# A change to a kernel

A Trainium2 kernel in raw Bass for eight cores. Each change is traced through the code before it is run; then its result is given, and at the end why.

## The inputs

From the reference program:

~~~python
D_MODEL = 1024
BATCH = 16
SEQ = 2048
DEPTH = 1
DEC_BATCH = 16
DEC_SEQ = 64
PAST_LEN = 4096
CHUNK = 64
N_MEM = 256
H_A = 8
DH_A = 64
BAND_CHUNKS = 8
WIN_A = BAND_CHUNKS * CHUNK
REL_CLIP = 128
H_B = 4
DH_B = 64
H_M = 4
DH_M = 128
D_A = H_A * DH_A
D_B = H_B * 2 * DH_B
D_M = H_M * DH_M
N_BRANCH = 3
D_IN = 3 * D_A + 3 * D_B + D_M + N_BRANCH * D_MODEL
D_FF = 2816
CONV_W = 3
Q_BLOCK = 128
EPS = 1e-6
NEG_INF = -1e30
def setup_inputs(seed: int = 0) -> dict:
    key = jax.random.key(seed)
    ks = iter(jax.random.split(key, 40))
    def nrm(shape, scale=1.0):
        return jax.random.normal(next(ks), shape, jnp.float32) * scale
    a_buf = min(WIN_A, PAST_LEN)
    return {
        "x_prompt": nrm((BATCH, SEQ, D_MODEL)),
        "x_sample": nrm((DEC_BATCH, DEC_SEQ, D_MODEL)),
        "mem_prompt": nrm((BATCH, N_MEM, D_MODEL)),
        "cache_a_k": nrm((DEPTH, DEC_BATCH, a_buf, H_A, DH_A)),
        "cache_a_v": nrm((DEPTH, DEC_BATCH, a_buf, H_A, DH_A)),
        "cache_b_k": nrm((DEPTH, DEC_BATCH, PAST_LEN, H_B, 2 * DH_B)),
        "cache_b_v": nrm((DEPTH, DEC_BATCH, PAST_LEN, H_B, 2 * DH_B)),
        "cache_mem_k": nrm((DEPTH, DEC_BATCH, N_MEM, H_M, DH_M)),
        "cache_mem_v": nrm((DEPTH, DEC_BATCH, N_MEM, H_M, DH_M)),
        "state_ffn_conv": nrm((DEPTH, DEC_BATCH, CONV_W - 1, D_FF)),
        "g_mix": 1.0 + nrm((DEPTH, D_MODEL), 0.02),
        "w_in": nrm((DEPTH, D_MODEL, D_IN), D_MODEL ** -0.5),
        "b_gate": nrm((DEPTH, N_BRANCH * D_MODEL), 0.02),
        "rel_bias": nrm((DEPTH, H_A, 2 * REL_CLIP + 1), 0.1),
        "lam_q": nrm((DEPTH, 2, DH_B), 0.1),
        "lam_k": nrm((DEPTH, 2, DH_B), 0.1),
        "g_sub": 1.0 + nrm((DEPTH, 2 * DH_B), 0.02),
        "g_mem": 1.0 + nrm((DEPTH, D_MODEL), 0.02),
        "w_mem_kv": nrm((DEPTH, D_MODEL, 2 * D_M), D_MODEL ** -0.5),
        "w_oa": nrm((DEPTH, D_A, D_MODEL), D_A ** -0.5),
        "w_ob": nrm((DEPTH, D_B, D_MODEL), D_B ** -0.5),
        "w_om": nrm((DEPTH, D_M, D_MODEL), D_M ** -0.5),
        "w_out": nrm((DEPTH, D_MODEL, D_MODEL), D_MODEL ** -0.5),
        "g_ffn": 1.0 + nrm((DEPTH, D_MODEL), 0.02),
        "w_up": nrm((DEPTH, D_MODEL, 2 * D_FF), D_MODEL ** -0.5),
        "w_conv": nrm((DEPTH, CONV_W, D_FF), CONV_W ** -0.5),
        "b_conv": nrm((DEPTH, D_FF), 0.02),
        "w_down": nrm((DEPTH, D_FF, D_MODEL), D_FF ** -0.5),
        "g_final": 1.0 + nrm((D_MODEL,), 0.02),
    }
~~~

## The kernel

This version passes the check below. Parts that the changes do not touch are left out, as marked.

~~~python
import functools
import numpy as np
from contextlib import ExitStack
import concourse.bass as bass
import concourse.mybir as mybir
from concourse.bass_utils import run_bass_kernel_spmd
F32 = mybir.dt.float32
BF16 = mybir.dt.bfloat16
AF = mybir.ActivationFunctionType
ALU = mybir.AluOpType
AX = mybir.AxisListType
D = 1024
KD = 8
SEQ = 2048
TS = 512
# ... lines 16 to 31 left out
        self.count = 0
class Values:
# ... lines 34 to 44 left out
    def up(self, name, *events):
        s = self.sema(name)
        s.count += 1
        for ev in events:
            self.events[ev] = (name, s.count)
        return s.handle, 1
# ... lines 51 to 56 left out
    def also(self, name, event):
        self.events[event] = (name, self.sema(name).count)
    def has(self, *event):
        return self.known is not None and event in self.known.events
# ... lines 61 to 64 left out
    def count(self, kind):
# ... lines 66 to 73 left out
    def wait_ge(self, *event):
        if self.values.known is None:
            return
        name, value = self.values.known.events[event]
        if self.passed.get(name, 0) < value:
            self.passed[name] = value
            self.e.wait_ge(self.values.sema(name).handle, value)
# ... lines 81 to 89 left out
def program(nc, es, v):
    pe, act, dve, pool, sp = [Engine(e, v) for e in (nc.tensor, nc.scalar, nc.vector, nc.gpsimd, nc.sync)]
    def din(name, shape):
        return nc.dram_tensor(name, list(shape), F32, kind="ExternalInput").ap()
    def dout(name, shape):
        return nc.dram_tensor(name, list(shape), F32, kind="ExternalOutput").ap()
# ... lines 96 to 112 left out
    pm_k = dout("pm_k", [2, 256, 512]); pm_v = dout("pm_v", [2, 256, 512])
# ... lines 114 to 117 left out
    ident = sb("ident", [128, 128], BF16); identf = sb("identf", [128, 128], F32)
# ... lines 119 to 127 left out
    kbT = sb("kbT", [128, 4, SEQ], BF16); vb = sb("vb", [128, 16, 4, 130], BF16)
    kaT = sb("kaT", [128, 4, 1024], BF16); va = sb("va", [128, 8, 8, 66], BF16)
# ... lines 130 to 133 left out
    omT = sb("omT", [128, 4, TS], BF16)
# ... lines 135 to 152 left out
    SAMPLE = 8
    prompt = lambda n: n < SAMPLE
    ntok = lambda n: TS if prompt(n) else 128
    tiles = lambda n: [(i * 128, 128) for i in range(4)] if prompt(n) else [(0, 64), (64, 64)]
# ... lines 157 to 162 left out
            norms += [("mix", n + 1, i) for i in range(len(tiles(n + 1)))]
# ... lines 164 to 209 left out
    def bank(key):
        return ps[v.of("gemm", key) % 7]
# ... lines 212 to 216 left out
        kind, n, i = key[0], key[1], key[2]
# ... lines 218 to 224 left out
    def t_norm(kind, n, i, tsz):
# ... lines 226 to 230 left out
        for k in range(KD):
            m = pe.e.transpose(out=psT[:, k * 128:k * 128 + tsz], in_=xn[0:tsz, u % 2, k * 128:(k + 1) * 128],
                               identity=ident[0:tsz, 0:tsz])
        m.then_inc(*v.up("pe_tr", ("tr", u)))
    ahead = [(n, i) for n in range(1, 9) for i in range(len(tiles(n)))]
    ahead_no = {key: k for k, key in enumerate(ahead)}
    def x_rows(kind, n, i):
        if kind == "mix" and n:
# ... lines 239 to 241 left out
    def s_ahead(n, i):
        k = ahead_no[(n, i)]
        if k >= 3:
            pn, pi = ahead[k - 3]
            sp.wait_ge("xn", norm_no[("mix", pn, pi)])
# ... lines 247 to 250 left out
        c0, tsz = tiles(n)[i]
        src = xp[n // 4, (n % 4) * TS + c0:(n % 4) * TS + c0 + tsz, :] if prompt(n) else xs[i, :, :]
        sp.e.dma_start(out=x_rows("mix", n, i)[0:tsz, :], in_=src).then_inc(*v.up_dma("ahead%d" % (k % 3), ("xin", "mix", n, i)))
    def a_stats(kind, n, i, tsz):
        u = norm_no[(kind, n, i)]
        r = stat[0:tsz, u % 32:u % 32 + 1]
        if kind in ("mix", "mem"):
# ... lines 258 to 270 left out
    def a_hT(kind, n, i, c0, tsz):
        u = norm_no[(kind, n, i)]
        if by_act(i):
            act.wait_ge("tr", u)
            act.e.activation(out=hT[:, :, c0:c0 + tsz], in_=psT.rearrange("p (k c) -> p k c", k=KD)[:, :, 0:tsz],
                             func=AF.Copy).then_inc(*v.up("a_hT", ("hT", u), ("bank7", v.of("bank7", ("norm", u)))))
    def d_xn(kind, n, i, tsz):
# ... lines 278 to 280 left out
        g = {"mix": 0, "ffn": 1, "mem": 2}[kind]
# ... lines 282 to 285 left out
    def d_hT(kind, n, i, c0, tsz):
        u = norm_no[(kind, n, i)]
        if not by_act(i):
            dve.wait_ge("tr", u)
            dve.e.tensor_copy(out=hT[:, :, c0:c0 + tsz], in_=psT.rearrange("p (k c) -> p k c", k=KD)[:, :, 0:tsz]
                              ).then_inc(*v.up("d_hT", ("hT", u), ("bank7", v.of("bank7", ("norm", u)))))
    def t_wait_hT(kind, n):
        for i in range(4 if kind == "mem" else len(tiles(n))):
            pe.wait_ge("hT", norm_no[(kind, n, i)])
    def a_stage(key, bk, tsz, ncol, dst):
        s = v.of("stg", key)
        if by_act(key[2]):
            act.wait_ge("full", key)
            if s >= 3:
                act.wait_ge("stored", s - 3)
                if v.has("vcopy", s - 3):
                    act.wait_ge("vcopy", s - 3)
            act.e.activation(out=stg[0:tsz, s % 3, 0:ncol], in_=bk[0:tsz, 0:ncol], func=AF.Copy
                             ).then_inc(*v.up("a_stg", ("stg", s), ("ev", key), freed(key)))
        act.wait_ge("stg", s)
        act.e.dma_start(out=dst, in_=stg[0:tsz, s % 3, 0:ncol]).then_inc(*v.up_dma("stored%d" % (s % 3), ("stored", s)))
    def d_stage(key, bk, tsz, ncol):
        s = v.of("stg", key)
        if not by_act(key[2]):
            dve.wait_ge("full", key)
            if s >= 3:
                dve.wait_ge("stored", s - 3)
                if v.has("vcopy", s - 3):
                    dve.wait_ge("vcopy", s - 3)
            dve.e.tensor_copy(out=stg[0:tsz, s % 3, 0:ncol], in_=bk[0:tsz, 0:ncol]
                              ).then_inc(*v.up("d_stg", ("stg", s), ("ev", key), freed(key)))
# ... lines 317 to 320 left out
    def t_fm(key, wv, c0, K, rhs, ncols, kpart=128):
# ... lines 322 to 325 left out
    def t_tm(key, lhs, tsz, wv, ncol, K, waits=None):
# ... lines 327 to 337 left out
    def t_mem():
# ... lines 339 to 345 left out
        for i in range(4):
            v.number("stg", ("tmk", 0, i))
            t_tm(("tmk", 0, i), lambda k: hT[:, k, i * 128:(i + 1) * 128], 128, wv, 512, KD)
        t_slot_done(("mem", 0), ("mem", 0))
        t_slot(("mem", 0), ("mem", 1))
        wv = wview(("mem", 0), ("mem", 1), 0, KD, 512)
        for i in range(4):
# ... lines 353 to 358 stand in the diff
            a_hT("mem", 0, i, i * 128, 128)
        for c in (0, 2):
# ... lines 361 to 369 stand in the diff
            d_hT("mem", 0, i, i * 128, 128)
        for c in (1, 3):
# ... lines 372 to 380 stand in the diff
                             ).then_inc(*v.up_dma("xin%d" % i, ("xin", "mem", 0, i)))
        for n, key in loads[0:NRING]:
            p_cast(n, key)
        pool.wait_ge("xn", norm_no[("mem", 0, 3)])
# ... lines 385 to 388 left out
        for i in range(4):
            p_copy(("tmv", 0, i), mv[:, i, :, 0:128], 128)
        p_cast(*loads[4])
    def p_load_x(n, i):
        c0, tsz = tiles(n)[i]
        src = xp[n // 4, (n % 4) * TS + c0:(n % 4) * TS + c0 + tsz, :] if prompt(n) else xs[i, :, :]
        if n == 0:
            pool.wait_ge("xn", norm_no[("mem", 0, i)])
        else:
            pool.wait_ge("stored_y", n - 1, i)
# ... lines 399 to 407 stand in the diff
    def q_half(kind, c, r):
        return q_rows(kind, c)[r:r + 64, :, r:r + 64]
    def v_new(kind, bb):
        return va[0:64, {"va": 0, "vb": 2}[kind] + bb, :, :].rearrange("p h d -> p (h d)")[:, 0:520].rearrange("p (h d) -> p h d", d=130)
    def tm_dram(kind, n, i):
        if not prompt(n):
            return {"tka": sa_k, "tva": sa_v}[kind][i, 448:512, :] if kind in ("tka", "tva") else {"tkb": sb_k, "tvb": sb_v}[kind][i, :, :]
        b, r = n // 4, (n % 4) * TS + i * 128
        if kind in ("tka", "tva"):
            return {"tka": pa_k, "tva": pa_v}[kind][b, i * 128:(i + 1) * 128, :]
        return {"tkb": pb_k, "tvb": pb_v}[kind][b, r:r + 128, :]
    def proj_parts(n):
        out = []
        for kind, g in PROJ[:4] if runs_late(n) else PROJ:
            fm = kind in ("ka", "kb", "qa", "qb", "qm")
            tm = kind in ("kb", "va", "vb") or (kind == "ka" and (last_t(n) or not prompt(n)))
            out.append((kind, g, fm, tm))
        return out
    def t_proj(n):
        t_wait_hT("mix", n)
        for kind, g, fm, tm in proj_parts(n):
# ... lines 429 to 433 left out
            if tm:
                for i, (c0, tsz) in enumerate(tiles(n)):
# ... lines 436 to 440 left out
    def a_proj(n):
        for kind, g, fm, tm in proj_parts(n):
            if fm:
                for c in (0, 2):
                    act.wait_ge("full", (kind, n, c))
                    if not prompt(n) and kind in ("qa", "qb"):
                        for r in (0, 64):
                            m = act.e.activation(out=q_half(kind, c, r), in_=bank((kind, n, c))[r:r + 64, 0:128].rearrange("p (b q) -> p b q", b=2), func=AF.Copy)
                        m.then_inc(*v.up("a_ev", ("ev", (kind, n, c)), freed((kind, n, c))))
                        continue
                    act.e.activation(out=fm_dst(kind, n, c), in_=bank((kind, n, c))[:, 0:ntok(n)], func=AF.Copy
                                     ).then_inc(*v.up("a_ev", ("ev", (kind, n, c)), freed((kind, n, c))))
            if tm:
                for i, (c0, tsz) in enumerate(tiles(n)):
                    key = ("t" + kind, n, i)
                    if staged(key):
                        a_stage(key, bank(key), tsz, 512, tm_dram("t" + kind, n, i))
                    elif by_act(i):
                        act.wait_ge("full", key)
                        act.e.activation(out=va[:, (4 * n + i) % 8, :, 0:64], in_=bank(key).rearrange("p (h d) -> p h d", h=8), func=AF.Copy
                                         ).then_inc(*v.up("a_ev", ("vrow", key), freed(key)))
    def d_proj(n):
        for kind, g, fm, tm in proj_parts(n):
            if fm:
                for c in (1, 3):
                    dve.wait_ge("full", (kind, n, c))
                    if not prompt(n) and kind in ("qa", "qb"):
                        for r in (0, 64):
                            m = dve.e.tensor_copy(out=q_half(kind, c, r), in_=bank((kind, n, c))[r:r + 64, 0:128].rearrange("p (b q) -> p b q", b=2))
                        m.then_inc(*v.up("d_ev", ("ev", (kind, n, c)), freed((kind, n, c))))
                        continue
                    dve.e.tensor_copy(out=fm_dst(kind, n, c), in_=bank((kind, n, c))[:, 0:ntok(n)]
                                      ).then_inc(*v.up("d_ev", ("ev", (kind, n, c)), freed((kind, n, c))))
            if tm:
                for i, (c0, tsz) in enumerate(tiles(n)):
                    key = ("t" + kind, n, i)
                    if staged(key):
                        d_stage(key, bank(key), tsz, 512)
                    elif not by_act(i):
                        dve.wait_ge("full", key)
                        dve.e.tensor_copy(out=va[:, (4 * n + i) % 8, :, 0:64], in_=bank(key).rearrange("p (h d) -> p h d", h=8)
                                          ).then_inc(*v.up("d_ev", ("vrow", key), freed(key)))
# ... lines 483 to 490 stand in the diff
            m.then_inc(*v.up("p_set", ("q_zero",)))
        for kind in ("vb",) if prompt(n) else ("vb", "va"):
            for i, (c0, tsz) in enumerate(tiles(n)):
                key = ("t" + kind, n, i)
                if prompt(n):
                    dst = vb[:, (4 * n + i) % 16, :, 0:128]
# ... lines 497 to 504 left out
    def items(n):
        t, out = n % 4, []
        for h in range(4):
            out.append(("M", h, 0, 0, 0, TS, h, True, True))
        for h in range(4):
            ks = [(4 * t + j, 128 * j) for j in range(4)] + [(kt, 0) for kt in range(4 * t)]
            for x, (kt, q0) in enumerate(ks):
                out.append(("B", h, kt, 0, q0, TS, 4 + h, x == 0, x == len(ks) - 1))
        for c in range(4):
            js = [j for j in (4, 5, 6, 7, 3, 2, 1, 0) if 4 * t - 4 + j >= 0]
            for x, j in enumerate(js):
                q0, q1 = (0, 128 * (j + 1)) if j <= 3 else (128 * (j - 4), TS)
                out.append(("A", c, 4 * t - 4 + j, j, q0, q1, 8 + c, x == 0, x == len(js) - 1))
        return out
    UNITS = [("M", h) for h in range(4)] + [("B", h) for h in range(4)] + [("A", c) for c in range(4)]
    def ends(its):
        return {it[6]: i for i, it in enumerate(its) if it[8]}
    def at(its, i, late):
        return [u for u, last in ends(its).items() if last + (late if isinstance(late, int) else late[UNITS[u][0]]) == i]
    TURN = {"A": 3, "B": 6, "M": 3}
    def diag(it, n):
        return it[0] == "B" and it[2] >= 4 * (n % 4)
    def o_block(kind, i, x):
        if kind == "A":
# ... lines 529 to 532 left out
    O_BANKS = {"A": 2, "B": 3, "M": 2}
    def o_bank(n, u, b):
        return ps[4 + v.of("obank", (n, u, b)) % 3]
    def late(n):
        rows = [("tka", i) for i in range(4)] if last_t(n) else []
        return [("ka", c) for c in range(4)] + rows + [("tva", i) for i in range(4)] + [("qa", c) for c in range(4)]
    @functools.lru_cache(None)
    def bank7_plan(n):
        its = items(n)
# ... lines 542 to 566 left out
    def runs_late(n):
        return prompt(n) and n > 0
# ... lines 569 to 591 left out
    def d_late(n, kind, j):
        dve.wait_ge("late", kind, n, j)
        free = ("bank7", v.of("bank7", (kind, n, j)))
        if last_t(n) and kind in ("tka", "tva"):
# ... lines 596 to 600 left out
        if kind == "tva":
            dve.e.tensor_copy(out=va[:, (4 * n + j) % 8, :, 0:64], in_=ps[7].rearrange("p (h d) -> p h d", h=8)
                              ).then_inc(*v.up("d_late", ("vrow", (kind, n, j)), free))
        elif kind in ("ka", "qa"):
            dve.e.tensor_copy(out=fm_dst(kind, n, j), in_=ps[7][:, :]).then_inc(*v.up("d_late", ("ev", (kind, n, j)), free))
    def p_late(n, kind, j):
        if last_t(n) and kind in ("tka", "tva"):
# ... lines 608 to 610 left out
    def t_qk(n, its, i):
        kind, h, kt, j, q0, q1, u, first, last = its[i]
# ... lines 613 to 619 left out
        else:
            if first:
                pe.wait_ge("ev", ("qa" if kind == "A" else "qb", n, h))
                if kind == "A":
                    pe.wait_ge("ev", ("ka", n, h))
            for x in range(2):
                r = slice(64 * x, 64 * x + 64)
                kT = kaT[r, h, (kt % 8) * 128:(kt % 8) * 128 + 128] if kind == "A" else kbT[r, h, kt * 128:(kt + 1) * 128]
                m = pe.e.matmul(ps[s + x][:, q0:q1], lhsT=kT, rhs=U[r, h + (0 if kind == "A" else 4), q0:q1], start=True, stop=True)
        m.then_inc(*v.up("pe_qk", ("qk", n, i)))
    def t_pv(n, its, i, opened):
        kind, h, kt, j, q0, q1, u, first, last = its[i]
# ... lines 632 to 639 left out
        for qt in range(q0 // 128, q1 // 128):
            for x in range(2):
# ... lines 642 to 645 left out
                vv = {"A": lambda: va[:, kt % 8, 2 * h + x, 0:65], "B": lambda: vb[:, kt, h, 0:129], "M": lambda: mv[:, 2 * (n // 4) + x, h, 0:129]}[kind]()
# ... lines 647 to 681 left out
    def a_exp(n, its, i):
        kind, h, kt, j, q0, q1, u, first, last = its[i]
# ... lines 684 to 689 left out
        own = [("p", n, i)] if kind == "M" or kind == "B" and not diag(its[i], n) else []
        if kind != "B":
            act.e.activation(out=p(q0, q1), in_=sc(q0, q1), func=AF.Exp, scale=0.125 if kind == "A" else float(128 ** -0.5)
# ... lines 693 to 697 left out
        c0, bias = (max(q0, 256), biasB0[:, 1, o:o + 1]) if h == 0 else (q0, biasB[:, h, o:o + 1])
        act.e.activation(out=p(c0, TS), in_=sc(c0, TS), func=AF.Exp, bias=bias, scale=0.125
                         ).then_inc(*v.up("a_exp", ("exp", n, i), *own))
    def a_attn(n):
        its = items(n)
        for i in range(len(its) + 6):
            if i < len(its):
                a_exp(n, its, i)
            for u in at(its, i, 5):
                if UNITS[u][0] == "B":
# ... lines 708 to 712 left out
    def d_mask(n, its, i):
        kind, h, kt, j, q0, q1, u, first, last = its[i]
# ... lines 715 to 720 left out
        elif kind == "A" and j >= 3:
# ... lines 722 to 725 left out
    def d_norm(n, u):
        kind, h = UNITS[u]
# ... lines 728 to 732 left out
        if kind != "B":
            wd, ch = (65, 2) if kind == "A" else (129, 1)
# ... lines 735 to 744 left out
        on = wk[:, 0:2, :].rearrange("p a c -> p (a c)").rearrange("p (e d) -> p e d", d=128)
# ... lines 746 to 772 left out
    def d_attn(n):
        its = items(n)
        if n:
            dve.wait_ge("ffn", n - 1, NFF - 1)
        for i in range(len(its) + 12):
# ... lines 778 to 781 left out
            for u in at(its, i, 3):
                if UNITS[u][0] == "B":
                    d_ssq_b(n, u)
            for u in at(its, i, 5):
                if UNITS[u][0] == "B":
                    d_sub_b(n, u)
            for what, u in emptied(n, i):
# ... lines 789 to 792 left out
                dst = (omT, obT, oaT)[u // 4][:, u % 4, :]
                dve.e.tensor_copy(out=dst, in_=psT[:, 0:512]).then_inc(*v.up("d_oT", ("oT", n, u), ("bank7", v.of("bank7", ("ot", n, u)))))
    def p_attn(n):
        its = items(n)
        for i, (kind, h, kt, j, q0, q1, u, first, last) in enumerate(its):
# ... lines 798 to 800 left out
            if kind == "A" and j < 3:
# ... lines 802 to 804 left out
            if kind == "B" and last:
# ... lines 806 to 810 left out
    SUNITS = [("B", 0), ("B", 1), ("A", 0), ("A", 1), ("M", 0), ("M", 1)]
    CACHED = {"A": 4, "B": 32, "M": 2}
    STILES = [(su, j) for su, (kind, bb) in enumerate(SUNITS) for j in range(CACHED[kind] + (kind != "M"))]
    new_keys = lambda su, j: j == CACHED[SUNITS[su][0]]
# ... lines 815 to 822 stand in the diff
    rows_s = lambda su: 64 if SUNITS[su][0] == "M" else 128
    pS = lambda w: pT[:, w % 4, 0, :]
# ... lines 825 to 844 stand in the diff
            return
        q = cache_no[STILES[i]]
        pe.wait_ge("kin", q // 2)
        if q % 2 == 0:
            w = v.number("bank7", ("sk", q))
            pe.wait_ge("bank7", w - 1)
# ... lines 851 to 857 stand in the diff
            return
        (su, j), (kind, bb) = STILES[i], SUNITS[STILES[i][0]]
        if i >= 2:
# ... lines 861 to 867 stand in the diff
            kT = lambda h: kTt[:, q % 2, h * 128:(h + 1) * 128]
        wd = 64 if kind == "M" else 128
        for h in range(4):
            rhs = U[:, 8 + h, bb * 64:bb * 64 + 64] if kind == "M" else q_rows("qa" if kind == "A" else "qb", h)[:, bb, :]
            m = pe.e.matmul(sbank(i)[0:nk, h * wd:(h + 1) * wd], lhsT=kT(h), rhs=rhs, start=True, stop=True, skip_group_check=True)
        m.then_inc(*v.up("pe_qk", ("sqk", i), *([] if new_keys(su, j) else [("kuse", q)])))
    def t_s_pv(i):
        (su, j), (kind, bb) = STILES[i], SUNITS[STILES[i][0]]
        w, M, first, last = v.number("pT", ("s", i)), rows_s(su), j == 0, i == S_END[su]
        if first and su >= 2:
            pe.wait_ge("s_out", su - 2)
        if new_keys(su, j):
            nk, vv = 64, v_new({"A": "va", "B": "vb"}[kind], bb)
# ... lines 881 to 887 stand in the diff
            m = pe.e.matmul(obank_s(su, h // 2)[0:M, (h % 2) * 129:(h % 2) * 129 + 129], lhsT=pS(w)[0:nk, h * M:(h + 1) * M], rhs=vv[0:nk, h, 0:129],
                            start=first and h % 2 == 0, stop=last, skip_group_check=True)
        m.then_inc(*v.up("pe_pv", ("pfree", w), *([] if new_keys(su, j) else [("vuse", q)]), *([("so", su)] if last else [])))
    def t_s_maps(su):
        pe.wait_ge("s_on", su)
        pe.e.matmul(obank_s(su, 0)[0:64, :], lhsT=foldf[:, :], rhs=wk[:, su % 2, :], start=True, stop=True).then_inc(*v.up("pe_maps", ("s_maps", su)))
    def t_s_turn(su):
        kind, bb = SUNITS[su]
        pe.wait_ge("s_rows", su)
        if kind == "A":
            for c in range(4):
                m = pe.e.matmul(obank_s(su, 1)[:, c * 64:(c + 1) * 64], lhsT=onorm[:, 0, c, :], rhs=fold[:, :], start=True, stop=True, skip_group_check=True)
        else:
            for h in range(4):
                m = pe.e.transpose(out=obank_s(su, 1).bitcast(BF16)[:, h * 64:(h + 1) * 64], in_=onorm[0:64, 1, h, :], identity=ident[0:64, 0:64])
# ... lines 903 to 905 left out
    def t_sample():
        all_free()
        for kind in ("ka", "kb", "qa", "qb", "qm"):
# ... lines 909 to 914 left out
        for i in range(len(STILES) + 4):
# ... lines 916 to 919 left out
            for su in behind(i, {"B": 2}):
                t_s_maps(su)
            for su in behind(i, {"A": 2, "M": 2, "B": 5}):
# ... lines 923 to 926 left out
    def a_s_exp(i):
        (su, j), (kind, bb) = STILES[i], SUNITS[STILES[i][0]]
# ... lines 929 to 931 left out
        own = [("sp", i)] if not new_keys(su, j) and (kind, j) != ("A", 3) else []
        if kind == "B":
# ... lines 934 to 952 left out
    def a_sample():
        for i in range(len(STILES) + 4):
            if i < len(STILES):
                a_s_exp(i)
            for su in behind(i, {"B": 3}):
                a_s_rms(su)
    def d_s_kT(i):
# ... lines 960 to 965 left out
        dve.e.tensor_copy(out=kTt[:, q % 2, :], in_=tbank(q)[:, 0:512]
                          ).then_inc(*v.up("d_kT", ("kT", q), *([("bank7", v.of("bank7", ("sk", q)))] if q % 2 == 0 else [])))
    def d_s_mask(i):
        (su, j), (kind, bb) = STILES[i], SUNITS[STILES[i][0]]
        p = pS(v.of("pT", ("s", i)))
        if kind == "A" and j >= 3:
# ... lines 972 to 975 left out
        elif kind == "B" and new_keys(su, j):
# ... lines 977 to 981 left out
    def d_s_norm(su):
        (kind, bb), M = SUNITS[su], rows_s(su)
# ... lines 984 to 991 left out
        if kind == "B":
# ... lines 993 to 999 left out
        if kind == "A":
            if bb:
# ... lines 1002 to 1006 left out
        else:
            dve.wait_ge("s_turned", 1 if bb == 0 else su - 1)
# ... lines 1009 to 1019 left out
    def d_s_out(su):
        kind, bb = SUNITS[su]
        bk = obank_s(su, 1) if kind == "A" else obank_s(su, 1).bitcast(BF16)
        dst = {"A": oaT, "B": obT, "M": omT}[kind][:, :, bb * 64:bb * 64 + 64]
        dve.wait_ge("s_turned", su)
        dve.e.tensor_copy(out=dst, in_=bk[:, 0:256].rearrange("p (c q) -> p c q", c=4)).then_inc(*v.up("d_oT", ("s_out", su)))
    def d_sample():
# ... lines 1027 to 1033 left out
        for i in range(len(STILES) + 7):
# ... lines 1035 to 1037 left out
            for su in behind(i, {"A": 1, "B": 1, "M": 1}):
                d_s_norm(su)
            for su in behind(i, {"B": 4}):
                d_s_sub(su)
            for su in behind(i, {"A": 3, "M": 3, "B": 6}):
                d_s_out(su)
    def p_sample():
        for p in range(NHELD // 2, len(cached) // 2):
            p_kv(p)
    def t_merge(n):
        c = ntok(n)
        for f in range(8):
            key = ("mg", f)
            t_slot(n, key)
            if f == 0 and prompt(n):
# ... lines 1053 to 1059 left out
            t_fm(("om", n, f), wview(n, key, 1024, 4, 128), 0, 4, lambda k: omT[:, k, 0:c], c)
            for bb in range(3):
                t_fm(("gt", n, f, bb), wview(n, key, 1536, KD, 384), bb * 128, KD, lambda k: hT[:, k, 0:c], c)
# ... lines 1063 to 1066 left out
        for i, (c0, tsz) in enumerate(tiles(n)):
# ... lines 1068 to 1073 left out
    def a_merge(n):
        c = ntok(n)
        for f in range(8):
            for bb in range(3):
                key = ("gt", n, f, bb)
# ... lines 1079 to 1081 left out
                elif prompt(n):
# ... lines 1083 to 1086 left out
                act.e.activation(out=wk[:, (f % 2) * 3 + bb, 0:c], in_=bank(key)[:, 0:c], func=AF.Sigmoid,
                                 bias=bg[:, bb * 8 + f:bb * 8 + f + 1]).then_inc(*v.up("a_gate", ("gate", n, f, bb), freed(key)))
    def d_merge(n):
        c = ntok(n)
        for f in range(8):
            for bb, kind in enumerate(("oa", "ob", "om")):
                key = (kind, n, f)
                g = wk[:, (f % 2) * 3 + bb, 0:c]
                dve.wait_ge("gate", n, f, bb)
                dve.wait_ge("full", key)
                dve.e.tensor_tensor(out=g, in0=bank(key)[:, 0:c], in1=g, op=ALU.mult).then_inc(*v.up("d_gate", ("gmul", n, f, bb), freed(key)))
        for i, (c0, tsz) in enumerate(tiles(n)):
            for cg in range(2):
# ... lines 1100 to 1103 left out
                dve.e.tensor_tensor(out=r, in0=bank(key)[0:tsz, 0:512], in1=r, op=ALU.add
# ... lines 1105 to 1107 left out
        if prompt(n):
            d_hT("ffn", n, 1, *tiles(n)[1])
        last = len(tiles(n)) - 1
        d_xn("ffn", n, last, tsz)
        d_hT("ffn", n, last, *tiles(n)[last])
    def p_merge(n):
        c = ntok(n)
        for f in range(8):
            g = [wk[:, (f % 2) * 3 + bb, 0:c] for bb in range(3)]
            if n < 2:
                p_cast(*loads[load_no[(n, ("mg", f))] + NRING])
            pool.wait_ge("gmul", n, f, 1)
            pool.e.tensor_tensor(out=g[0], in0=g[0], in1=g[1], op=ALU.add).then_inc(*v.up("p_m", ("m01", n, f)))
# ... lines 1121 to 1126 stand in the diff
    def seqs(n):
        return 1 if prompt(n) else 2
    def by_seq(n, ap):
        return ap.rearrange("p (b q) -> p b q", b=seqs(n))
# ... lines 1131 to 1133 left out
    def t_up(n, keys, c0, c1):
        for kind, cc in keys:
# ... lines 1136 to 1140 left out
            for k in range(KD):
                m = pe.e.matmul(bank(key)[:, c0:c1], lhsT=wv[:, k, (cc % 2) * 128:(cc % 2 + 1) * 128], rhs=hT[:, k, c0:c1],
# ... lines 1143 to 1147 left out
    def t_ffn(n):
        c = ntok(n)
        groups = [(kind, cc) for cc in range(NFF) for kind in ("ua", "ug")]
        if prompt(n):
# ... lines 1152 to 1165 left out
        if last_t(n) or not prompt(n):
            for hb in range(seqs(n)):
# ... lines 1168 to 1171 left out
                for j in range(2):
                    m = pe.e.transpose(out=bk[0:NFF, j * 128:(j + 1) * 128], in_=ahist[:, hb, :, j], identity=identf[:, :])
                m.then_inc(*v.up("pe_gemm", ("full", key)))
        nxt = tiles(n + 1) if n < SAMPLE else []
        for cg in range(2):
            for part, (k0, k1) in enumerate(DN_K):
                t_slot(n, ("dn", cg, part))
                wv = wview(n, ("dn", cg, part), 0, k1 - k0, 512)
                for i, (c0, tsz) in enumerate(tiles(n)):
# ... lines 1181 to 1183 left out
                    for k in range(k0, k1):
                        pe.wait_ge("ffn", n, k)
                        m = pe.e.matmul(bank(key)[0:tsz, :], lhsT=U[:, k, c0:c0 + tsz], rhs=wv[:, k - k0, :], start=(k == 0), stop=(k == NFF - 1))
# ... lines 1187 to 1192 left out
                if 0 <= i < len(nxt):
                    t_norm("mix", n + 1, i, nxt[i][1])
    def a_ffn(n):
        for i, (c0, tsz) in enumerate(tiles(n)):
            a_stats("ffn", n, i, tsz)
            if i:
                a_hT("ffn", n, i - 1, *tiles(n)[i - 1])
        a_hT("ffn", n, len(tiles(n)) - 1, *tiles(n)[-1])
        for c in range(NFF):
# ... lines 1202 to 1209 left out
            act.e.activation(out=rows_a(n, s, 2), in_=by_seq(n, bank(key)[:, 0:ntok(n)]), func=AF.Copy).then_inc(*v.up("a_up", ("a", n, c), freed(key)))
# ... lines 1211 to 1213 left out
        if last_t(n) or not prompt(n):
            for hb in range(seqs(n)):
# ... lines 1216 to 1221 left out
                act.e.activation(out=stg[0:NFF, s % 3, 0:256], in_=bank(key)[0:NFF, 0:256], func=AF.Copy
                                 ).then_inc(*v.up("a_stg", ("stg", s), freed(key)))
                act.wait_ge("stg", s)
                dst = (pconv[n // 4] if prompt(n) else sconv[hb]).rearrange("j (c p) -> c j p", p=128)
                act.e.dma_start(out=dst, in_=stg[0:NFF, s % 3, 0:256].rearrange("c (j p) -> c j p", j=2)
                                ).then_inc(*v.up_dma("stored%d" % (s % 3), ("stored", s)))
        nxt = tiles(n + 1) if n < SAMPLE else []
        for i, (c0, tsz) in enumerate(nxt):
            a_stats("mix", n + 1, i, tsz)
            if i:
                a_hT("mix", n + 1, i - 1, *nxt[i - 1])
        if nxt:
            a_hT("mix", n + 1, len(nxt) - 1, *nxt[-1])
    def d_ffn(n):
        for c in range(NFF):
# ... lines 1237 to 1253 left out
            dve.e.tensor_tensor(out=U[:, c, 0:ntok(n)], in0=bank(key)[:, 0:ntok(n)], in1=wk[:, 3 + c % 3, 0:ntok(n)], op=ALU.mult
                                ).then_inc(*v.up("d_ffn", ("ffn", n, c), freed(key)))
        nxt = tiles(n + 1) if n < SAMPLE else []
        def res2(cg):
            for i, (c0, tsz) in enumerate(tiles(n)):
# ... lines 1259 to 1261 left out
                dve.e.tensor_tensor(out=r, in0=bank(key)[0:tsz, 0:512], in1=r, op=ALU.add
                                    ).then_inc(*v.up("d_res", ("res2", n, i, cg), freed(key)))
        for i in range(min(2, len(nxt))):
            d_xn("mix", n + 1, i, nxt[i][1])
        if nxt:
            d_hT("mix", n + 1, 0, *nxt[0])
            if len(nxt) > 2:
                d_xn("mix", n + 1, 2, nxt[2][1])
            d_hT("mix", n + 1, 1, *nxt[1])
        res2(0)
        for i in range(2, len(nxt)):
            if i > 2:
                d_xn("mix", n + 1, i, nxt[i][1])
            d_hT("mix", n + 1, i, *nxt[i])
        res2(1)
    def p_ffn(n):
        for c in range(NFF):
# ... lines 1279 to 1281 left out
            elif n:
                pool.wait_ge("conv", n - 1, NFF - 3 + (c - (NFF % 3)) % 3)
            if not prompt(n):
                pool.wait_ge("hist_in")
            pool.e.tensor_copy(out=rows_a(n, s, 0, 2), in_=ahist[:, 0:seqs(n), c, :]).then_inc(*v.up("p_head", ("head", n, c)))
# ... lines 1287 to 1294 stand in the diff
            for x in range(3):
                p_cast(n, ("dn", 1, x))
    def a_fin(n):
        for i, (c0, tsz) in enumerate(tiles(n)):
            a_stats("fin", n, i, tsz)
            act.wait_ge("yfin", n, i)
            dst = y_p[n // 4, (n % 4) * TS + c0:(n % 4) * TS + c0 + tsz, :] if prompt(n) else y_s[i, :, :]
            act.e.dma_start(out=dst, in_=xt[0:tsz, i, :]).then_inc(*v.up_dma("stored_y%d" % i, ("stored_y", n, i)))
    def d_fin(n):
        for i, (c0, tsz) in enumerate(tiles(n)):
# ... lines 1305 to 1309 left out
    def p_fin(n):
        if n < 8:
            for i in range(len(tiles(n + 1))):
                p_load_x(n + 1, i)
    rel = U[:, 0:20, :].rearrange("p a c -> p (a c)").bitcast(F32).rearrange("p (h c) -> p h c", h=8)
    def s_setup():
        sp.e.dma_start(out=gb[:, 2, :], in_=g4[1, :, :]).then_inc(*v.up_dma("gainm", ("gain", "mem", 0)))
        sp.e.dma_start(out=gb[:, 0, :], in_=g4[0, :, :]).then_inc(*v.up_dma("gain0", ("gain", "mix", 0)))
# ... lines 1318 to 1326 left out
    def p_setup():
        pool.e.dma_start(out=ident[:], in_=ident_d[:, :]).then_inc(*v.up_dma("ident", ("ident",)))
        pool.e.memset(va[:, :, :, 64:65], 1.0)
        pool.e.memset(vb[:, :, :, 128:129], 1.0)
        pool.e.memset(mv[:, :, :, 128:129], 1.0)
        pool.e.memset(ahist[:, 0, :, :], 0.0).then_inc(*v.up("p_set", ("setup_p",)))
    def d_setup():
        dve.e.memset(mapw[0:64, :], 1.0)
        dve.wait_ge("const")
        dve.e.tensor_tensor(out=foldf[:], in0=identf[:, 0:64], in1=identf[:, 64:128], op=ALU.add)
        dve.e.tensor_tensor(out=fold[:], in0=identf[:, 0:64], in1=identf[:, 64:128], op=ALU.add)
        dve.e.tensor_scalar(out=gsubr[:], in0=gsubr[:], scalar1=1.0 - LAM_INIT, scalar2=None, op0=ALU.mult)
        dve.e.tensor_scalar(out=nrb[:], in0=rbfar[:], scalar1=-1.0, scalar2=None, op0=ALU.mult).then_inc(*v.up("d_set", ("nrb",)))
        dve.e.tensor_tensor(out=wk[:, 0, 0:128], in0=wk[:, 0, 0:128], in1=wk[:, 0, 128:256], op=ALU.mult).then_inc(*v.up("d_set", ("qk_lam",)))
        dve.wait_ge("qk_lam")
        dve.e.tensor_reduce(out=lams[:, 0:1], in_=wk[:, 0, 0:64], axis=AX.X, op=ALU.add)
        dve.e.tensor_reduce(out=lams[:, 1:2], in_=wk[:, 0, 64:128], axis=AX.X, op=ALU.add).then_inc(*v.up("d_set", ("lams",)))
        for h in range(4):
            dve.e.tensor_scalar(out=biasB[:, h, :], in0=wk[:, 1, 0:16], scalar1=SLOPES[h], scalar2=None, op0=ALU.mult)
            dve.e.tensor_scalar(out=biasS[:, h, :], in0=wk[:, 1, 16:49], scalar1=SLOPES[h], scalar2=None, op0=ALU.mult)
        for i in range(2):
            dve.e.tensor_scalar(out=biasB0[:, i, :], in0=wk[:, 1, 0:16], scalar1=SLOPES[0],
                                scalar2=SLOPES[0] * (128.0 if i == 0 else -128.0), op0=ALU.mult, op1=ALU.add)
        dve.e.tensor_scalar(out=wk[:, 0, 256:384], in0=wk[:, 0, 256:384], scalar1=0.0, scalar2=None, op0=ALU.max
                            ).then_inc(*v.up("d_set", ("kmq",)))
        dve.wait_ge("mc")
        for h in range(4):
            dve.e.memset(mcorr[64:128, h, 0:64], 0.0)
        dve.wait_ge("strip", 7)
        dve.e.memset(strip[64:128, :, 0:64], 0.0)
        dve.e.memset(strip[0:64, :, 576:640], 0.0)
        dve.wait_ge("elam")
        dve.e.tensor_tensor(out=nlam[:], in0=lams[:, 1:2], in1=lams[:, 0:1], op=ALU.subtract).then_inc(*v.up("d_set", ("nlam0",)))
        dve.wait_ge("nlam0")
        dve.e.tensor_scalar(out=nlam[:], in0=nlam[:], scalar1=-LAM_INIT, scalar2=None, op0=ALU.add).then_inc(*v.up("d_set", ("nlam",)))
        dve.wait_ge("nlam")
        dve.e.tensor_copy(out=mapw[64:128, :], in_=nlam[64:128, :]).then_inc(*v.up("d_set", ("setup_d",)))
        dve.wait_ge("setup_d")
    def a_setup():
        act.wait_ge("lams")
        act.e.activation(out=lams[:], in_=lams[:], func=AF.Exp).then_inc(*v.up("a_set", ("elam",)))
        act.wait_ge("kmq")
        for h in range(4):
            x = act.e.activation(out=mcorr[:, h, :], in_=wk[:, 0, 256:384], func=AF.Exp, scale=-2.0 * SLOPES[h])
        x.then_inc(*v.up("a_set", ("mc",)))
        act.wait_ge("nrb")
        for h in range(8):
            act.wait_ge("rel")
            act.e.activation(out=strip[:, h, :], in_=rel[:, h, :], func=AF.Exp, bias=nrb[:, h:h + 1]
                             ).then_inc(*v.up("a_set", ("strip", h)))
    def tensor_program():
        pe.wait_ge("ident")
        for n in range(9):
            if n == 0:
                t_mem()
                for i in range(4):
                    t_norm("mix", n, i, 128)
            t_proj(n)
            if prompt(n):
                t_attn(n)
            else:
                t_sample()
            t_merge(n)
            t_ffn(n)
    def scalar_program():
# ... lines 1392 to 1401 stand in the diff
            else:
                a_sample()
            a_merge(n)
            a_ffn(n)
            a_fin(n)
    def vector_program():
# ... lines 1408 to 1417 stand in the diff
            else:
                d_sample()
            d_merge(n)
            d_ffn(n)
            d_fin(n)
    def gpsimd_program():
        p_setup()
        for n in range(9):
            if prompt(n) and n % 4 == 0:
                if n:
                    pool.wait_ge("full", ("cs", 3, 0))
                    pool.e.memset(ahist[:, 0, :, :], 0.0).then_inc(*v.up("p_set", ("hist0",)))
# ... lines 1430 to 1433 left out
            if prompt(n):
# ... lines 1435 to 1440 left out
    def sync_program():
        s_setup()
        for w, (n, key) in enumerate(loads):
# ... lines 1444 to 1450 left out
            if n != ("mem", 0) and n < SAMPLE:
                nxt = len(tiles(n + 1))
# ... lines 1453 to 1466 left out
        for s in range(v.count("stg")):
# ... lines 1468 to 1477 left out
def lay_slots(w_in, w_mem, w_oa, w_ob, w_om, w_out, w_up, w_down):
    def cols(W, c0, c1, k0=0, k1=None):
# ... lines 1480 to 1483 left out
    for idx, key in enumerate(SLOT_KEYS):
        kind, i = key[:2]
        if kind in ("mem", "in", "out"):
# ... lines 1487 to 1497 left out
def kernel(x_prompt, x_sample, mem_prompt, cache_a_k, cache_a_v, cache_b_k, cache_b_v,
# ... lines 1499 to 1518 left out
    ident = np.eye(128, dtype=np.float32)
# ... lines 1520 to 1522 left out
    shared = dict(wslots=lay_slots(w_in[0], w_mem_kv[0], w_oa[0], w_ob[0], w_om[0], w_out[0], w_up[0], w_down[0]), g4=g4, bgT=bgT, wcT=wcT, bcT=bcT,
                  gsubr=gsubr, lamq=lamq, lamk=lamk, relT=relT, rbfar=rbfar, ident=ident, kmq=kmq, posB=posB, posS=posS)
# ... lines 1525 to 1528 left out
        m.update(xp=f(x_prompt[sl]), xs=f(x_sample[sl]), memp=f(mem_prompt[sl]),
                 cak=f(np.asarray(cache_a_k[0, sl]).reshape(2, 512, 512)), cav=f(np.asarray(cache_a_v[0, sl]).reshape(2, 512, 512)),
                 cbk=f(np.asarray(cache_b_k[0, sl]).reshape(2, LPAST, 512)), cbv=f(np.asarray(cache_b_v[0, sl]).reshape(2, LPAST, 512)),
                 cmk=f(np.asarray(cache_mem_k[0, sl]).reshape(2, 256, 512)), cmv=f(np.asarray(cache_mem_v[0, sl]).reshape(2, 256, 512)),
                 sconvT=f(np.asarray(state_ffn_conv[0, sl]).reshape(2, 2, NFF, 128).transpose(3, 0, 2, 1)))
# ... lines 1534 to 1547 left out
~~~

## The check

Each version is built for the chip and then run in the instruction-level simulator with its race detector on. The run must end, and the outputs must be finite and agree with the reference within bounds. A version can fail by a data race, a semaphore race, a deadlock, NaN or inf, wrong values, a read of memory that it has not written, or a refusal by the build. The simulator fills memory that was never written with NaN and refuses most reads of bytes that still belong to an earlier tile. The race detector takes semaphore waits and drains, with what follows from them, as order. Queue order serves between TensorE's matmuls and transposes, except in the row-tile case below; on another engine it does not order a compute instruction's write after an earlier compute instruction's read, whatever the distance. It also counts as data races, when nothing orders them, two engines on one PSUM bank and 32-partition quadrant, reads included; two matmuls from different row tiles of one tiling mode into one bank and quadrant; and two Pool instructions in which different Q7 cores both read or both write the same 16 partitions, the cores being counted from each operand's start partition. A wait on an engine's compute instruction covers its earlier compute instructions. Most reads of SBUF or PSUM bytes last written under another tensor's name are refused, padding included.

## Change 1, to the kernel above

~~~diff
--- before.py
+++ after.py
@@ -353,6 +353,7 @@
             v.number("stg", ("tmv", 0, i))
             t_tm(("tmv", 0, i), lambda k: hT[:, k, i * 128:(i + 1) * 128], 128, wv, 512, KD)
         t_slot_done(("mem", 0), ("mem", 1))
+    MEM_ROWS = [(kind, i) for kind in ("tmk", "tmv") for i in range(4)]
     def a_mem():
         for i in range(4):
             a_stats("mem", 0, i, 128)
@@ -361,9 +362,10 @@
             act.wait_ge("full", ("mk", 0, c))
             act.e.activation(out=mkT[:, c, :], in_=bank(("mk", 0, c))[:, :], func=AF.Copy
                              ).then_inc(*v.up("a_ev", ("ev", ("mk", 0, c)), freed(("mk", 0, c))))
-        for kind, out in (("tmk", pm_k), ("tmv", pm_v)):
-            for i in range(4):
-                a_stage((kind, 0, i), bank((kind, 0, i)), 128, 512, out[i // 2, (i % 2) * 128:(i % 2 + 1) * 128, :])
+        a_mem_rows(MEM_ROWS[:3])
+    def a_mem_rows(rows):
+        for kind, i in rows:
+            a_stage((kind, 0, i), bank((kind, 0, i)), 128, 512, {"tmk": pm_k, "tmv": pm_v}[kind][i // 2, (i % 2) * 128:(i % 2 + 1) * 128, :])
     def d_mem():
         for i in range(4):
             d_xn("mem", 0, i, 128)
@@ -372,9 +374,10 @@
             dve.wait_ge("full", ("mk", 0, c))
             dve.e.tensor_copy(out=mkT[:, c, :], in_=bank(("mk", 0, c))[:, :]
                               ).then_inc(*v.up("d_ev", ("ev", ("mk", 0, c)), freed(("mk", 0, c))))
-        for kind in ("tmk", "tmv"):
-            for i in range(4):
-                d_stage((kind, 0, i), bank((kind, 0, i)), 128, 512)
+        d_mem_rows(MEM_ROWS[:3])
+    def d_mem_rows(rows):
+        for kind, i in rows:
+            d_stage((kind, 0, i), bank((kind, 0, i)), 128, 512)
     def p_mem():
         for i in range(4):
             pool.e.dma_start(out=xt[:, i, :], in_=memp[i // 2, (i % 2) * 128:(i % 2 + 1) * 128, :]
@@ -399,9 +402,9 @@
         pool.e.dma_start(out=xt[0:tsz, i, :], in_=src).then_inc(*v.up_dma("xin%d" % i, ("xres", n, i), *([("xin", "mix", 0, i)] if n == 0 else [])))
     def fm_dst(kind, n, c):
         if kind == "ka":
-            return kaT[:, c, (n % 2) * TS:(n % 2) * TS + TS] if prompt(n) else kaT[:, c, 0:128]
+            return kaT[:, c, (n % 2) * TS:(n % 2) * TS + TS] if prompt(n) else omT[:, c, 128:256]
         if kind == "kb":
-            return kbT[:, c, (n % 4) * TS:(n % 4 + 1) * TS] if prompt(n) else kaT[:, c, 128:256]
+            return kbT[:, c, (n % 4) * TS:(n % 4 + 1) * TS] if prompt(n) else omT[:, c, 256:384]
         return U[:, {"qa": 0, "qb": 4, "qm": 8}[kind] + c, 0:ntok(n)]
     def q_rows(kind, c):
         return U[:, {"qa": 0, "qb": 4}[kind] + c, 0:256].rearrange("p (b x) -> p b x", b=2)
@@ -483,8 +486,10 @@
     def p_proj(n):
         if not prompt(n):
             pool.wait_ge("pv", 7, len(items(7)) - 1)
-            for s in range(4):
-                m = pool.e.memset(va[0:64, s, :, :].rearrange("p h d -> p (h d)")[:, 0:520].rearrange("p (h d) -> p h d", d=130)[:, :, 128:129], 1.0)
+            for s in range(8):
+                m = pool.e.memset(va[:, s, :, :].rearrange("p h d -> p (h d)")[:, 0:520].rearrange("p (h d) -> p h d", d=130)[:, :, 128:129], 1.0)
+            m.then_inc(*v.up("p_set", ("v_ones",)))
+            pool.wait_ge("v_ones")
             pool.wait_ge("full", ("dn", 7, 1, 3))
             for r in (0, 64):
                 m = pool.e.memset(U[r:r + 64, 0:8, 0:256].rearrange("p c (b x) -> p c b x", b=2)[:, :, :, 64 - r:128 - r], 0.0)
@@ -815,8 +820,13 @@
     cached = [x for x in STILES if not new_keys(*x)]
     cache_no = {x: q for q, x in enumerate(cached)}
     S_END = {su: max(i for i, x in enumerate(STILES) if x[0] == su) for su in range(6)}
-    NHELD = 16
-    khome = kbT[:, :, :].rearrange("p a c -> p (a c)").rearrange("p (t c) -> p t c", c=512)
+    NHELD = 24
+    tiles_of = lambda t: t[:, :, :].rearrange("p a c -> p (a c)").rearrange("p (t c) -> p t c", c=512)
+    va_rows = lambda s: va[:, s, :, :].rearrange("p h d -> p (h d)")[:, 0:520].rearrange("p (h d) -> p h d", d=130)
+    def khome(h, count=1):
+        return tiles_of(kbT)[:, h:h + count, :] if h < 16 else tiles_of(kaT)[:, h - 16:h - 16 + count, :]
+    def vhome(h):
+        return vb[:, h, :, :] if h < 16 else mv[:, h - 16, :, :] if h < 20 else va_rows(h - 16)
     sbank = lambda i: ps[i % 2]
     tbank = lambda q: (ps[7] if q % 2 == 0 else ps[2]).bitcast(BF16)
     obank_s = lambda su, b: ps[3 + 2 * (su % 2) + b]
@@ -825,20 +835,20 @@
     def p_kv(p):
         su, j = cached[2 * p]
         kind, bb = SUNITS[su]
-        h, end = (2 * p) % NHELD, [i for i, it in enumerate(items(7)) if it[0] == "B"][-1]
+        h, end = (2 * p) % NHELD, len(items(7)) - 1
         kc, vc = {"A": (cak, cav), "B": (cbk, cbv), "M": (cmk, cmv)}[kind]
         if 2 * p >= NHELD:
             pool.wait_ge("ktr", 2 * p + 1 - NHELD)
         else:
             pool.wait_ge("qk", 7, end)
-        pool.e.dma_start(out=khome[:, h:h + 2, :], in_=kc[bb, j * 128:(j + 2) * 128, :].rearrange("(t p) c -> p t c", p=128)
+        pool.e.dma_start(out=khome(h, 2), in_=kc[bb, j * 128:(j + 2) * 128, :].rearrange("(t p) c -> p t c", p=128)
                          ).then_inc(*v.up_dma("kin%d" % (h // 2), ("kin", p)))
         if 2 * p >= NHELD:
             pool.wait_ge("vuse", 2 * p + 1 - NHELD)
         else:
             pool.wait_ge("pv", 7, end)
         for t in range(2):
-            pool.e.dma_start(out=vb[:, h + t, :, 0:128], in_=vc[bb, (j + t) * 128:(j + t + 1) * 128, :].rearrange("p (h d) -> p h d", h=4)
+            pool.e.dma_start(out=vhome(h + t)[:, :, 0:128], in_=vc[bb, (j + t) * 128:(j + t + 1) * 128, :].rearrange("p (h d) -> p h d", h=4)
                              ).then_inc(*v.up_dma("vin%d" % (h + t), ("vin", 2 * p + t)))
     def t_s_turn_keys(i):
         if i >= len(STILES) or STILES[i] not in cache_no:
@@ -851,7 +861,7 @@
         elif q >= 2:
             pe.wait_ge("kT", q - 2)
         for c in range(4):
-            m = pe.e.transpose(out=tbank(q)[:, c * 128:(c + 1) * 128], in_=khome[:, q % NHELD, c * 128:(c + 1) * 128], identity=ident[:, :])
+            m = pe.e.transpose(out=tbank(q)[:, c * 128:(c + 1) * 128], in_=khome(q % NHELD)[:, 0, c * 128:(c + 1) * 128], identity=ident[:, :])
         m.then_inc(*v.up("pe_ktr", ("ktr", q)))
     def t_s_qk(i):
         if i >= len(STILES):
@@ -861,7 +871,7 @@
             pe.wait_ge("sexp", i - 2)
         if new_keys(su, j):
             nk = 64
-            kT = lambda h: kaT[:, h, {"A": 0, "B": 128}[kind] + bb * 64:{"A": 0, "B": 128}[kind] + bb * 64 + 64]
+            kT = lambda h: omT[:, h, {"A": 128, "B": 256}[kind] + bb * 64:{"A": 128, "B": 256}[kind] + bb * 64 + 64]
         else:
             q, nk = cache_no[(su, j)], 128
             pe.wait_ge("kT", q)
@@ -881,7 +891,7 @@
             pe.wait_ge("vrow", ({"A": "tva", "B": "tvb"}[kind], SAMPLE, bb))
         else:
             q, nk = cache_no[(su, j)], 128
-            vv = vb[:, q % NHELD, :, :]
+            vv = vhome(q % NHELD)
             pe.wait_ge("vin", q)
         pe.wait_ge("sp", i)
         for h in range(4):
@@ -1121,6 +1131,8 @@
             pool.wait_ge("gmul", n, f, 2)
             pool.wait_ge("m01", n, f)
             pool.e.tensor_tensor(out=U[:, f, 0:c], in0=g[0], in1=g[2], op=ALU.add).then_inc(*v.up("p_m", ("m", n, f)))
+            if n == 7:
+                p_kv(f)
         if n < 2:
             for x in range(2):
                 p_cast(n, ("up", x + 1))
@@ -1287,8 +1299,8 @@
             pool.wait_ge("a", n, c)
             pool.wait_ge("head", n, c)
             pool.e.tensor_copy(out=ahist[:, 0:seqs(n), c, :], in_=rows_a(n, s, ntok(n) // seqs(n), 2)).then_inc(*v.up("p_hist", ("hist", n, c)))
-            if n == 7 and c % 2 == 0 and c < NHELD:
-                p_kv(c // 2)
+            if n == 7 and c % 2 == 0 and c < 8:
+                p_kv(8 + c // 2)
             if n < 2 and c % 2:
                 p_cast(*loads[load_no[(n, ("up", c // 2))] + NRING])
         if n < 2:
@@ -1392,10 +1404,13 @@
         for n in range(9):
             if n == 0:
                 a_mem()
-                a_setup()
                 for i, (c0, tsz) in enumerate(tiles(n)):
                     a_stats("mix", n, i, tsz)
-                    a_hT("mix", n, i, c0, tsz)
+                    if i:
+                        a_hT("mix", n, i - 1, *tiles(n)[i - 1])
+                a_hT("mix", n, 3, *tiles(n)[3])
+                a_mem_rows(MEM_ROWS[3:])
+                a_setup()
             a_proj(n)
             if prompt(n):
                 a_attn(n)
@@ -1408,10 +1423,13 @@
         for n in range(9):
             if n == 0:
                 d_mem()
-                d_setup()
                 for i, (c0, tsz) in enumerate(tiles(n)):
                     d_xn("mix", n, i, tsz)
-                    d_hT("mix", n, i, c0, tsz)
+                    if i:
+                        d_hT("mix", n, i - 1, *tiles(n)[i - 1])
+                d_hT("mix", n, 3, *tiles(n)[3])
+                d_mem_rows(MEM_ROWS[3:])
+                d_setup()
             d_proj(n)
             if prompt(n):
                 d_attn(n)
~~~

### Trace

1. Hunks, in order.
   - `MEM_ROWS`, `a_mem_rows`, `d_mem_rows`: the memory staging is split, rows 0-2 in `a_mem`/`d_mem` and rows 3-7 later (`stg`, gemm banks, `stored*`).
   - `fm_dst`: the sample ka/kb go to omT columns 128:256 and 256:384 instead of kaT.
   - `p_proj`: ones are set on eight va slots over 128 partitions, with a new event `v_ones` on `p_set`.
   - `NHELD` 24: `khome` spans kbT and kaT; `vhome` spans vb, mv and va slots 4-7. `kin` has 12 names and `vin` 24.
   - `p_kv`: the guard is the last item of tile 7.
   - `t_s_turn_keys`, `t_s_qk` and `t_s_pv` follow the new homes.
   - `p_merge(7)` issues pairs 0-7 and `p_ffn(7)` pairs 8-11.
   - `scalar_program`, `vector_program`: the mix norm of tile 0 is staggered; remaining rows and setup follow it.

2. Banks after the split. `bank` is number % 7. mk takes numbers 0-3, tmk 4-7, tmv 8-11. The last gemm, tmv 3 (number 11, bank 4), needs number 4, tmk 0, which is in `MEM_ROWS[:3]`. tmk 3 (number 7) needs mk 0; tmv 0-2 need mk 1-3. PE therefore finishes `t_mem` with rows 3-7 unstaged. The mix transposes use bank 7. The first projection gemm, number 12, needs tmk 1, already staged. No cycle here.

3. Does early mix hT overwrite the memory hT while tmv reads it? `a_hT` and `d_hT` wait `("tr", u)`, incremented by a transpose later in PE order than all `t_mem` matmuls. PE matmuls complete in program order, per the Trainium skill's tensor engine page. Closed.

4. Staggered norm, tile 0. DVE runs xn0, xn1, hT0, xn2, hT1, xn3, hT2, hT3; ACT runs stats0, stats1, hT0, stats2 and so on. With two xn slots, xn2 needs tr0 and xn3 needs tr1. tr1 needs bank 7 after hT0, which precedes xn2 or stats2 on its own engine. tr2 needs hT1, which precedes xn3 or stats3. It unwinds whichever engine `by_act` picks.

5. Staging slots. Rows 0-2 have s = 0-2 and skip the `s >= 3` waits. Row s = 7 waits `stored` 4 and, where present, `vcopy` 4, from `p_copy(("tmv", 0, 0))`. ACT issues stores in order, and each DVE row is staged by DVE.

6. Could Pool block? `p_copy` of the tmv rows now needs rows staged after the mix norm, and the mix norm needs x from `p_load_x(0, i)`. If those loads stood after the copies, the kernel would deadlock. The call is in omitted lines (385 to 388, before the copies, or 1430 to 1433). Printed lines show only that `p_load_x` waits `xn` of the memory rows, and that `pool.wait_ge("xn", norm_no[("mem", 0, 3)])` stands before the omitted four. The cycle is not shown; this stays a residual risk.

7. Setup now runs after the mix norm. Readers of its results: ACT reads biasB after `act.wait_ge("kmq")`, and the DVE kmq instruction follows the biasB writes. `lams`/`elam`, `kmq`/`mc` and `strip` handshake in matching order, both engines reaching them after the same rows. wk is rewritten by DVE only after `dve.wait_ge("setup_d")`.

8. `rel` aliases `U[:, 0:20]`, read by ACT in the strip loop. DVE writes into U in `d_proj` follow `dve.wait_ge("strip", 7)`. ACT's own q writes need a semaphore path, since queue order does not order a write after a read. Formerly hT from DVE came after setup and gave it; now it does not.
   One remaining path is through DVE's projection work. `late` holds ka, va and qa, so `PROJ[:4]` are kb, vb, qb and qm. If kb comes first, kb takes numbers 12-15 and tkb 16-19; number 20 needs kb 1 (13), freed by DVE after setup. If vb comes first, ACT's `act.wait_ge("stg", s)` on a DVE row gives the order. Only a q kind in first place would race. `PROJ` is left out, so no race is established.

9. omT as key home. At tile 8, ACT and DVE write columns 128:384 after `full` of ka/kb. Those gemms follow the merge-7 matmuls reading `omT[:, k, 0:c]` on PE. `d_s_out` writes columns 0:128 and merge 8 reads 0:128: disjoint. The new-key read uses 128 + bb·64 and 256 + bb·64, the same bytes. `t_sample` loops over the ka and kb kinds; its wait body is omitted but served the same events before.

10. K homes. kaT is 4 × 1024 = 4096 columns, eight tiles of 512; h = 16..22 maps to 0..6, in pairs. Pair 7 ends at h = 15, so no pair straddles. Guard: `pool.wait_ge("qk", 7, end)` with the last A item, the last reader of kaT; PE order covers earlier ones, the B items on kbT included. Tile 7 reads kt 0-15 of B and all eight kaT blocks, so their earlier writers are ordered through PE.

11. V homes. h = 16-19 are the four mv blocks; their last readers, the M items, precede `pv` end. Column 128 of mv was set to 1.0 in `p_setup`, and copies write 0:128. h = 20-23 are va slots 4-7; `v_new` uses 0-3. The 4 × 130 = 520 columns fit in 8 × 66 = 528. The DMA writes 0:128 of each 130 and the memset writes column 128: disjoint even in flight. The bytes keep the name va.

12. Who orders the ones of va slots 4-7 before PE? `t_s_pv` waits `vin`, a DMA event. But `q_zero` comes later on Pool, and the zeroed q halves must be ordered before PE's qk; its wait lies in omitted lines. A wait on it covers the memsets.

13. Pool cores. The va memset on 128 partitions writes 64-127 with cores 4-7; the U memset at start 64 writes those partitions with cores 0-3. `pool.wait_ge("v_ones")` stands between. The later U memset and v copies at start 0 use the same cores for 0-63.

14. Ring in `p_sample`. There are 76 cached tiles, 38 pairs; merge gives 0-7, `c` = 0, 2, 4, 6 gives 8-11, and `range(12, 38)` the rest. Pair 12 has h = 0 and waits `ktr` 1 and `vuse` 1. Pair 37 has h = 74 % 24 = 2 and waits `ktr` 51, `vuse` 51. PE waits `kin`/`vin` before those uses, so each semaphore is passed before reuse. M tiles q = 72-75 land on homes 0-3. PE's key lookahead is far below 24: no cycle.

15. Space and legality. No tensor grows. Twelve DMA semaphores are added; the total cannot be formed. The casting DMAs remain on Pool, as required.

16. Weighing. No printed line fails. The riskiest new access is the cached V in va slots 4-7, closed by `pool.wait_ge("pv", 7, end)` and the disjoint ones column. Residual risks are the place of `p_load_x(0, i)` (deadlock) and the first kind of `PROJ` (a race on `rel`). The forecast is that it passes.

Verdict before the run: it passes the check (chance of passing: 75 in 100).

### Result

The version passed the check.

## Why change 1 passed

A near version failed with a data race:

~~~text
RaceCondition: Serialization hazard (Pool instruction with Q7 core 4 writing SBUF partitions 64-79 then Pool instruction with Q7 core 0 writing SBUF partitions 64-79): the earlier instruction is Pool instruction #775 and engine Pool is only synchronized with Pool instructions through #765 when the current instruction issues; two Q7 cores both reading, or both writing, the same 16 SBUF partitions at the same time can corrupt data and hang the Pool engine (seen on trn2 hardware). Make the Pool engine wait for the earlier instruction's completion before it issues the current one.
Earlier instruction:
[cut]
~~~

From that version to this one:

~~~diff
--- before.py
+++ after.py
@@ -489,4 +489,6 @@
             for s in range(8):
                 m = pool.e.memset(va[:, s, :, :].rearrange("p h d -> p (h d)")[:, 0:520].rearrange("p (h d) -> p h d", d=130)[:, :, 128:129], 1.0)
+            m.then_inc(*v.up("p_set", ("v_ones",)))
+            pool.wait_ge("v_ones")
             pool.wait_ge("full", ("dn", 7, 1, 3))
             for r in (0, 64):
~~~

The change widens the sample-tile ones from `va[0:64, s, ...]` to all 128 partitions of eight `va` slots, because slots 4-7 now hold cached V rows. Right behind them on Pool stands `pool.e.memset(U[r:r + 64, 0:8, 0:256]...)` for `r` in (0, 64). Q7 cores are counted from the operand's start partition. The `va` memsets start at 0, so core 4 writes partitions 64-79; the `U` memset at `r = 64` starts at 64, so core 0 writes the same partitions. Different bytes do not help: the rule concerns two cores writing the same 16 partitions.

The lines that keep it right are `m.then_inc(*v.up("p_set", ("v_ones",)))` and `pool.wait_ge("v_ones")`. The wait on the last memset covers the seven earlier ones. Without these lines the near version failed with exactly this pair of cores, 4 then 0, on partitions 64-79; the later instruction is the `U` memset at 64, and the earlier one a widened `va` memset, likely the last. The GPSIMD page agrees that Pool program order is no barrier between cores.

In the passing kernel before the change, the `va` memsets covered only partitions 0-63, starting at 0, so they shared no partition with the memset starting at 64. The wait on `("full", ("dn", 7, 1, 3))` orders nothing among Pool memsets.

On a chip. No chip run of this version is shown, and a pass in the simulator leaves that open.

The trace in hindsight. The forecast was right. Step 13 decided it: cores 4-7 of the `va` memset against cores 0-3 of the `U` memset, parted by the `v_ones` wait. Recounted: 76 cached tiles (64 B, 8 A, 4 M), 38 pairs, pair 37 on home 2, memory numbers 0-11, 520 of 528 columns. No step that bears on the result is false; step 7's sentence on `wk` is too wide, since `d_setup` itself rewrites parts of `wk` before `dve.wait_ge("setup_d")`, and only the later reuse follows that wait. Step 16 named another riskiest access, the V rows in `va`, though its step 13 held the real one. The pass settles, in the simulator, step 6's doubt about `p_load_x` and step 8's about `rel`; those lines and `PROJ` are left out. Steps 9 and 12 also leaned on omitted waits.

To carry over. When a Pool write is widened to more partitions, recount the Q7 cores from each start partition against neighbouring Pool instructions, and look for a completion wait between those that share partitions under different cores.
